# A change to a kernel

A Trainium2 kernel in raw Bass. Each change is traced through the code before it is run; then its result is given, and at the end why.

## The inputs

From the reference program:

~~~python
D_MODEL = 1024
BATCH = 1
SEQ = 256
DEPTH = 1
HEAD_DIM = 64
ROPE_THETA = 500000.0
LN_EPS = 1e-5
NSA_HEADS = 8
NSA_KV_HEADS = 2
CMP_LEN = 32
CMP_STRIDE = 16
CMP_HIDDEN = 128
SEL_BLOCK = 64
SEL_COUNT = 16
WINDOW = 512
NSA_Q_CHUNK = 64
FORCE_BONUS = 1e4
DSA_HEADS = 4
IDX_HEADS = 8
IDX_DIM = 32
DSA_TOPK_MAX = 256
DSA_Q_CHUNK = 128
MEM_HEADS = 4
MEM_LEN = 256
PEER_HEADS = 8
PEER_N_KEYS = 128
PEER_KEY_DIM = 256
PEER_TOPK = 16
PEER_CHUNK = 128
PEER_N_EXPERTS = PEER_N_KEYS * PEER_N_KEYS
DEEPNORM_ALPHA = (2.0 * DEPTH) ** 0.25
DEEPNORM_BETA = (8.0 * DEPTH) ** -0.25
IN_SPLITS = (
    NSA_HEADS * HEAD_DIM,
    6 * NSA_KV_HEADS * HEAD_DIM,
    3 * NSA_HEADS,
    DSA_HEADS * HEAD_DIM,
    2 * HEAD_DIM,
    IDX_HEADS * IDX_DIM,
    IDX_DIM,
    IDX_HEADS,
    MEM_HEADS * HEAD_DIM,
)
IN_WIDTH = sum(IN_SPLITS)
kernel_name = 'hybrid_nsa_dsa_mem_peer_deepnorm'
_drawn_inputs = setup_inputs
def setup_inputs(seed: int = 0) -> dict:
    key = jax.random.key(seed)
    ks = jax.random.split(key, 24)
    f32 = jnp.float32
    d = HEAD_DIM
    nrm = lambda k, shape, s: jax.random.normal(k, shape, f32) * s
    x = nrm(ks[0], (BATCH, SEQ, D_MODEL), 1.0)
    mem = nrm(ks[1], (BATCH, MEM_LEN, D_MODEL), 1.0)
    start = jax.random.randint(ks[2], (BATCH, 1), 0, 2048)
    positions = (start + jnp.arange(SEQ)[None, :]).astype(jnp.int32)
    half = PEER_KEY_DIM // 2
    return {
        'x': x,
        'mem': mem,
        'positions': positions,
        'w_in': nrm(ks[3], (DEPTH, D_MODEL, IN_WIDTH), D_MODEL ** -0.5),
        'nsa_pe_k': nrm(ks[4], (DEPTH, CMP_LEN, d), 0.1),
        'nsa_pe_v': nrm(ks[5], (DEPTH, CMP_LEN, d), 0.1),
        'nsa_cmp_w1_k': nrm(ks[6], (DEPTH, CMP_LEN * d, CMP_HIDDEN), (CMP_LEN * d) ** -0.5),
        'nsa_cmp_w2_k': nrm(ks[7], (DEPTH, CMP_HIDDEN, d), CMP_HIDDEN ** -0.5),
        'nsa_cmp_w1_v': nrm(ks[8], (DEPTH, CMP_LEN * d, CMP_HIDDEN), (CMP_LEN * d) ** -0.5),
        'nsa_cmp_w2_v': nrm(ks[9], (DEPTH, CMP_HIDDEN, d), CMP_HIDDEN ** -0.5),
        'w_mem_kv': nrm(ks[10], (DEPTH, D_MODEL, 2 * MEM_HEADS * d), D_MODEL ** -0.5),
        'w_out': nrm(ks[11], (DEPTH, D_MODEL, D_MODEL), D_MODEL ** -0.5 * DEEPNORM_BETA),
        'ln1_g': 1.0 + nrm(ks[12], (DEPTH, D_MODEL), 0.02),
        'ln1_b': nrm(ks[13], (DEPTH, D_MODEL), 0.02),
        'peer_w_query': nrm(ks[14], (DEPTH, D_MODEL, PEER_HEADS * PEER_KEY_DIM), D_MODEL ** -0.5),
        'peer_sub_keys_1': nrm(ks[15], (DEPTH, PEER_N_KEYS, half), half ** -0.5),
        'peer_sub_keys_2': nrm(ks[16], (DEPTH, PEER_N_KEYS, half), half ** -0.5),
        'peer_u': nrm(ks[17], (DEPTH, PEER_N_EXPERTS, D_MODEL), D_MODEL ** -0.5),
        'peer_v': nrm(ks[18], (DEPTH, PEER_N_EXPERTS, D_MODEL), DEEPNORM_BETA),
        'ln2_g': 1.0 + nrm(ks[19], (DEPTH, D_MODEL), 0.02),
        'ln2_b': nrm(ks[20], (DEPTH, D_MODEL), 0.02),
    }
def setup_inputs(seed=0):
    import zlib
    import numpy as np
    out = dict(_drawn_inputs(seed))
    spreads = {}
    factors = {'nsa_pe_k': 6.483, 'ln2_g': 2.842, 'ln2_b': 2.949}
    for name, (base, spread) in spreads.items():
        noise = np.random.default_rng([zlib.crc32(name.encode()), seed]).standard_normal(out[name].shape)
        drawn = base * np.exp(spread * noise) if base else spread * noise
        out[name] = jnp.asarray(drawn.astype(out[name].dtype))
    for name, factor in factors.items():
        out[name] = (out[name] * factor).astype(out[name].dtype)
    return out
~~~

## The kernel

This version passes the check below. Parts that the changes do not touch are left out, as marked.

~~~python
from contextlib import ExitStack
from itertools import chain
import numpy as np
import concourse.bass as bass
import concourse.mybir as mybir
F32 = mybir.dt.float32
F32R = mybir.dt.float32r
I32 = mybir.dt.int32
U32 = mybir.dt.uint32
ALU = mybir.AluOpType
ACT = mybir.ActivationFunctionType
AX_X = mybir.AxisListType.X
P = 128
D = 1024
S = 256
T = S // P
KD = D // P
HD = 64
SCALE = HD ** -0.5
# ... lines 20 to 25 left out
PH = 8
# ... lines 27 to 37 left out
POOL_HOT = 2
# ... lines 39 to 70 left out
K_ID, K_IOTA, K_TRI, K_CB, K_FREQ = 0, 128, 256, 512, 512 + T * NC
# ... lines 72 to 81 left out
    for at, half in ((0, 8), (8, 4)):
# ... lines 83 to 87 left out
A_X = A_TT + SLOTS * S
A_PT = A_X + 1024
A_CX = A_PT + 1024
# ... lines 91 to 98 left out
RING = 7
# ... lines 100 to 104 left out
A_END = A_EQ + PH * HK * (NLEAD + NCAND)
# ... lines 106 to 108 left out
UNITS = ([(0, kind, g, ALL4) for kind in ("sel", "win") for g in range(2)]
         + [(0, "dsa", 0, EVEN), (0, "dsa", 0, ODD)]
         + [(1, "sel", g, hs) for g in range(2) for hs in PAIRS] + [(1, "win", 0, hs) for hs in PAIRS]
         + [(0, "mem", 0, EVEN), (0, "mem", 0, ODD)]
         + [(1, "win", 1, hs) for hs in PAIRS]
         + [(1, "dsa", 0, EVEN), (1, "dsa", 0, ODD), (1, "mem", 0, EVEN), (1, "mem", 0, ODD)])
NU = len(UNITS)
FIRST1 = 6
# ... lines 117 to 124 stand in the diff
    with ExitStack() as ctx:
        def sb(name, shape, dt=F32):
            return ctx.enter_context(nc.sbuf_tensor(name, shape, dt))
        def sem(name):
            return ctx.enter_context(nc.semaphore(name))
        arena = sb("arena", [P, A_ALL])
        slab_at = nc.sbuf_base
        slab = sb("slab", [P, 4 * 4096 + 128])
# ... lines 133 to 136 left out
        x1hl = nc.alloc_sbuf_tensor_at("x1hl", [P, KD, 2, S], F32R, offset=slab_at + 4 * 12416)
        xs = sb("xs", [P, T, D])
# ... lines 139 to 142 left out
        oh = slab[:, 4096:6144].rearrange("p (b a q n) -> p b a q n", b=2, a=2, q=4)
# ... lines 144 to 150 left out
        ps = ctx.enter_context(nc.psum_tensor("ps", [P, 8, 512], F32))
# ... lines 152 to 157 left out
        def small(n):
            at[0] += n
            assert at[0] <= 8320 - 6144 - K_ALL
            return sm[:, at[0] - n:at[0]]
        posf = small(T)
        ang = small(T * 12).rearrange("p (t f) -> p t f", t=T)
        turns = small(T * 12).rearrange("p (t f) -> p t f", t=T)
        cosv = small(T * 12).rearrange("p (t f) -> p t f", t=T)
        sinv = small(T * 12).rearrange("p (t f) -> p t f", t=T)
        gate = small(T * 24).rearrange("p (t h b) -> p t h b", t=T, b=3)
        iw = small(T * 8).rearrange("p (t h) -> p t h", t=T)
        kcbd = small(32)
        bnst1 = small(T * 12).rearrange("p (t a n) -> p t a n", t=T, a=2)
        mean1 = small(T * 2).rearrange("p (t n) -> p t n", t=T)
# ... lines 172 to 179 stand in the diff
        w2k_sb = gel[:, 1, 0:P]
        w2v_sb = gel[:, 1, P:P + HD]
        qT = gel[:, 0, :].rearrange("p (b t) -> p b t", b=2)
        subk_sb = small(2 * P).rearrange("p (a n) -> p a n", a=2)
# ... lines 184 to 187 left out
        ring = ar(A_RING, RING * 1024).rearrange("p (b n) -> p b n", b=RING)
# ... lines 189 to 204 left out
        TT = ar(A_TT, SLOTS * S).rearrange("p (s t) -> p s t", s=SLOTS)
        xb = [ar(A_X, 512), ar(A_X + 512, 512), ar(A_X2, 512)]
# ... lines 207 to 209 left out
        ocs = [oh[:, 1 - t, :, :, :].rearrange("p a b c -> p (a b c)") for t in range(T)]
        ghk = ar(A_CX, 32)
        ghv = ar(A_CX + 32, 256).rearrange("p (g j b) -> p g j b", g=2, j=4)
        vbd = ar(A_CX + 288, 512).rearrange("p (g j n) -> p g j n", g=2, j=4)
# ... lines 214 to 221 stand in the diff
        IX = ar(A_V + 512, 512).bitcast(U32).rearrange("p (t b k) -> p t b k", t=T, b=2 * PH)
        IF = ar(A_R, 256).rearrange("p (b k) -> p b k", b=2 * PH)
        cand = ar(A_R + 256, PH * NCAND).rearrange("p (h c) -> p h c", h=PH)
        cande = ar(A_R + 656, PH * NCAND).rearrange("p (h c) -> p h c", h=PH)
        tv = ar(A_R + 1056, 128).rearrange("p (h k) -> p h k", h=PH)
        ti = ar(A_R + 1184, 128).bitcast(U32).rearrange("p (h k) -> p h k", h=PH)
        tf = ar(A_R + 1312, 128).rearrange("p (h k) -> p h k", h=PH)
        gs = ar(A_R + 1440, 16)
        ex = ar(A_EX, 768).rearrange("p (t a s) -> p t a s", t=T, a=3)
        te = ar(A_EX + 768, 256).rearrange("p (t h k) -> p t h k", t=T, h=PH)
        eq = [ar(A_EQ, PH * HK * NLEAD), ar(A_EQ + PH * HK * NLEAD, PH * HK * NCAND)]
# ... lines 233 to 238 left out
        l_const, l_pos, l_pe, l_x = sem("l_const"), sem("l_pos"), sem("l_pe"), sem("l_x")
        l_mT, l_wmk, l_wmv, l_wmq = (sem(n) for n in ("l_mT", "l_wmk", "l_wmv", "l_wmq"))
        l_w = [sem(f"l_wtok{n}") for n in range(len(CHUNKS))]
        l_first = [sem(f"l_first{k}") for k in range(KD // 2)]
        l_w1, l_w2, l_wo, l_ln1 = sem("l_w1"), sem("l_w2"), sem("l_wo"), sem("l_ln1")
        l_ring = [sem(f"l_ring{b}") for b in range(RING)]
        l_sk, l_ln2 = sem("l_sk"), sem("l_ln2")
        pe_proj, h_saved = sem("pe_proj"), sem("h_saved")
        pe_memp, mem_saved = sem("pe_memp"), sem("mem_saved")
        dve_chain = sem("dve_chain")
        ang_ready, trig = sem("ang_ready"), sem("trig")
        roped = sem("roped")
        gate_exp = sem("gate_exp")
        pe_tr, tr_saved = sem("pe_tr"), sem("tr_saved")
        flat_ready, pe_hid, hid_act = sem("flat_ready"), sem("pe_hid"), sem("hid_act")
# ... lines 254 to 263 stand in the diff
        topped = sem("topped")
        g_shift, g_exp, route_ready = sem("g_shift"), sem("g_exp"), sem("route_ready")
        pe_rT, rT_saved = sem("pe_rT"), sem("rT_saved")
        n2_ready, oh2_ready = sem("n2_ready"), sem("oh2_ready")
        hot_dist, oh3_ready = sem("hot_dist"), sem("oh3_ready")
        oh_ready, pe_g = sem("oh_ready"), sem("pe_g")
        u_in = [sem(f"u_in{b}") for b in range(UR)]
        v_in = [sem(f"v_in{b}") for b in range(VR)]
        u_hi, u_lo, v_hi, v_lo = sem("u_hi"), sem("u_lo"), sem("v_hi"), sem("v_lo")
        pe_h, gelu_done, pre_gated, gated = sem("pe_h"), sem("gelu_done"), sem("pre_gated"), sem("gated")
        ones_low, ones_high, ones_mid, one_ready = (sem(n) for n in ("ones_low", "ones_high", "ones_mid", "one_ready"))
        a_hi, a_lo, pe_y = sem("a_hi"), sem("a_lo"), sem("pe_y")
        pe_tail, var2, root2 = sem("pe_tail"), sem("var2"), sem("root2")
# ... lines 277 to 282 stand in the diff
            return oh[:, g % 2]
        def gate_bank(g):
            return (2, 3, 6, 7)[g % GB]
# ... lines 286 to 297 left out
        def _(sp):
            for k in range(0, KD, 2):
                sp.dma_start(xT_sb[:, k:k + 2, :], xT[:, k:k + 2, :]).then_inc(l_first[k // 2], 16)
                sp.dma_start(w_t[:, k:k + 2, 0:512], w_tok[:, k:k + 2, 0:512]).then_inc(l_first[k // 2], 16)
            for n, (c0, w) in list(enumerate(CHUNKS))[1:]:
                sp.dma_start(w_t[:, :, c0:c0 + w], w_tok[:, :, c0:c0 + w]).then_inc(l_w[n], 16)
            sp.dma_start(w_mq, w_memq).then_inc(l_wmq, 16)
            sp.dma_start(memT_sb, memT).then_inc(l_mT, 16)
            sp.dma_start(w_mk, w_memk).then_inc(l_wmk, 16)
# ... lines 307 to 313 stand in the diff
                if j >= RING:
                    sp.wait_ge(pe_q, j - RING + 1)
                sp.dma_start(ring[:, j % RING, :], wq[j % (2 * PH)]).then_inc(l_ring[j % RING], 16)
            def load_u(c):
                if c >= UR:
                    sp.wait_ge(pe_h, c - UR + 1)
                sp.dma_start(u_raw(c), uT[c]).then_inc(u_in[c % UR], 16)
            for j in range(RING - 2):
                load_query(j)
# ... lines 323 to 329 stand in the diff
            for c in (0, 1, 4, 5):
                load_u(c)
            for j in range(22, 28):
                load_query(j)
            sp.wait_ge(topped, 1)
            for c in (2, 3):
                load_u(c)
            for j in range(28, 4 * PH):
                load_query(j)
            for c in range(UR, NK):
                load_u(c)
            for c in range(NK):
                if c == 0:
                    sp.wait_ge(pe_g, GN)
                elif 4 <= c < VR:
                    sp.wait_ge(pe_h, (NK - 1, NK, NK - 5, NK - 4)[c - 4])
                elif c >= VR:
                    sp.wait_ge(pe_y, c - VR + 1)
                sp.dma_start(raw[:, v_slot(c), :], pv[c]).then_inc(v_in[c % VR], 16)
            for t in range(T):
                for half in range(2):
                    cs = slice(half * 512, (half + 1) * 512)
                    sp.wait_ge(y_ready, 2 * t + half + 1)
                    sp.dma_start(out[t * P:(t + 1) * P, cs], xs[:, t, cs]).then_inc(stored, 16)
            sp.wait_ge(stored, 32 * T)
        @block.gpsimd
        def _(pool):
# ... lines 357 to 363 left out
            pool.wait_ge(q_saved, 4 * PH)
# ... lines 365 to 369 left out
            def onehots(g):
# ... lines 371 to 374 left out
                for q in range(POOL_HOT):
                    ins = nc.gpsimd.tensor_scalar(hot(g)[:, 0, q, :], iota, n2[:, g % 2, q:q + 1], None, ALU.is_equal)
                ins.then_inc(oh2_ready, 1)
# ... lines 378 to 388 left out
        def _(pe):
            def mm(o, lhsT, rhs, start, stop):
                return nc.tensor.matmul(o, lhsT, rhs, start=start, stop=stop, skip_group_check=True)
# ... lines 392 to 475 left out
            def compress_hidden():
                pe.wait_ge(l_w1, 32)
                for a in range(2):
                    pe.wait_ge(flat_ready, a + 1)
                    for l in range(LP):
                        last = mm(ps[:, 3, 32 * a:32 * a + 2 * NC], w1[:, a, l, :],
# ... lines 482 to 485 left out
            def compress_kv():
                pe.wait_ge(l_w2, 32)
                pe.wait_ge(hid_act, 3)
                mm(ps[:, 3, 64:64 + 2 * NC], w2k_sb, ghk[:, 0:2 * NC], True, True)
                for g in range(2):
                    last = mm(ps[:, 3, 128 + g * HD:128 + (g + 1) * HD],
                              ghv[:, g, :, :].rearrange("p j b -> p (j b)"), w2v_sb, False, True)
                last.then_inc(pe_kv, 1)
            def cmp_scores(t):
# ... lines 495 to 501 stand in the diff
            def cmp_turn(t):
                pe.wait_ge(cp_ready, t + 1)
                for g in range(2):
                    last = nc.tensor.transpose(ps[:, 3, 256 + g * P:256 + (g + 1) * P],
                                               pcp[:, 4 * g:4 * g + 4, :].rearrange("p h b -> p (h b)"), ident)
                last.then_inc(pe_cT, 1)
# ... lines 508 to 517 stand in the diff
                if u == 0:
                    pe.wait_ge(relu_done, 4)
                elif k == "mem":
                    pe.wait_ge(mem_saved, 4)
                elif u == FIRST1:
                    pe.wait_ge(tr_saved, 6)
                if u >= 2:
                    if UNITS[u - 2][1] == "mem":
                        pe.wait_ge(exp_done, u - 1)
                    else:
                        pe.wait_ge(neg_ready, u - 1)
                q0, q1 = t * P, (t + 1) * P
                for i, j in enumerate(heads):
                    if k in ("sel", "win"):
                        r = slice(64 * g, 64 * g + 64)
                        ops = (TT[r, NQ + j, q0:q1], TT[r, KS if k == "sel" else KW, 0:w])
                    elif k == "dsa":
                        r = slice(64 * (j % 2), 64 * (j % 2) + 64)
                        ops = (TT[r, DQ + j // 2, q0:q1], TT[r, KDD, 0:w])
                    else:
                        r = slice(64 * (j % 2), 64 * (j % 2) + 64)
                        ops = (mq[r, 0, j // 2, q0:q1], mq[r, 1, j // 2, :])
                    last = mm(ps[:, u % 2, i * w:(i + 1) * w], *ops, i == 0, True)
                last.then_inc(pe_s, 1)
# ... lines 542 to 548 stand in the diff
                last.then_inc(pe_pT, 1)
            def outputs(u):
                t, k, g, heads = UNITS[u]
                nb = width(t, k) // P
# ... lines 553 to 562 stand in the diff
                            v = h[:, b, C_VS + g * HD:C_VS + (g + 1) * HD]
                        elif k == "win":
                            v = h[:, b, C_VW + g * HD:C_VW + (g + 1) * HD]
                        elif k == "dsa":
                            v = h[:, b, C_VD:C_VD + HD]
                        else:
                            v = mq[:, 2, b, j * HD:(j + 1) * HD]
                        if k in ("sel", "win"):
                            o = ps[:, 6, (4 * g + j) * HD:(4 * g + j + 1) * HD]
# ... lines 572 to 585 stand in the diff
                                               ocs[t][:, (4 * part + i) * P:(4 * part + i + 1) * P], ident)
                last.then_inc(pe_pT, 1)
            def mix(t):
                parts = (1, 0) if t == 0 else (0, 1)
# ... lines 590 to 592 left out
                else:
                    pe.wait_ge(exp_done, NU)
                for part in parts:
                    pe.wait_ge(pT_saved, nth("o", t, part) + 1)
                    for half in range(2):
                        for k in range(4 * part, 4 * part + 4):
                            first, final = (part, k % 4) == (parts[0], 0), (part, k % 4) == (parts[1], 3)
                            last = mm(ps[:, 4 * (1 - t) + half, :], oT[t][:, k * P:(k + 1) * P],
                                      w_o[:, k, half * 512:(half + 1) * 512], first, final)
                            if final:
                                last.then_inc(pe_mix, 1)
                            yield
            def turn_x1(t):
                pe.wait_ge(x1_ready, t + 1)
                for part in range(2):
                    pe.wait_ge(pT_saved, nth("x", t, part))
                    for i in range(4):
                        last = nc.tensor.transpose(ps[:, 2, i * P:(i + 1) * P],
                                                   xs[:, t, (4 * part + i) * P:(4 * part + i + 1) * P], ident)
                    last.then_inc(pe_pT, 1)
            def subkey_scores(j):
                pe.wait_ge(q_saved, j + 1)
                if j >= 1:
                    pe.wait_ge(sk_saved, j)
                mm(ps[:, 3, 0:P], qT[:, j % 2, :], subk_sb[:, j % 2, :], True, True).then_inc(pe_sk, 1)
            def query(j):
# ... lines 619 to 625 stand in the diff
                if j >= 2:
                    pe.wait_ge(q_saved, j - 1)
                for k in range(KD):
                    last = mm(ps[:, 4 + j % 2, 0:P], ring[:, j % RING, k * P:(k + 1) * P], x1T[t][:, k, :],
                              k == 0, k == KD - 1)
                last.then_inc(pe_q, 1)
                if j >= 1:
                    subkey_scores(j - 1)
# ... lines 634 to 666 left out
            for u in range(FIRST1, NU):
# ... lines 668 to 698 left out
                if u == 12:
                    cmp_scores(0)
                if u == 16:
# ... lines 702 to 715 stand in the diff
                query(j)
            subkey_scores(4 * PH - 1)
            def expert_in(c):
# ... lines 719 to 721 left out
                for k in range(KD):
                    ks = slice(k * P, (k + 1) * P)
                    ws = ((hi[:, c % UH, ks], 0), (hi[:, c % UH, ks], 1), (u_rest_of(c)[:, ks], 0))
                    for m, (w, part) in enumerate(ws):
                        last = mm(ps[:, c % 2, 0:S], w, x1hl[:, k, part, :], k == 0 and m == 0,
# ... lines 727 to 775 left out
        def _(act):
# ... lines 777 to 779 left out
            def save_projection(t, n):
# ... lines 781 to 783 left out
                nc.scalar.copy(h[:, t, c0:c0 + w], ps[:, 4 + i % 2, 0:w]).then_inc(h_saved, 1)
# ... lines 785 to 788 left out
            def save_memory(m):
                act.wait_ge(pe_memp, m + 1)
                nc.scalar.copy(mq[:, m // 2, m % 2, :], ps[:, 4 + m % 2, 0:S]).then_inc(mem_saved, 1)
            def save_tokens(t, q):
                act.wait_ge(pe_tr, t * 4 + q + 1)
                v = ps[:, q if t == 0 else 3, :].rearrange("p (s n) -> p s n", s=4)
                if q < 3:
                    nc.scalar.copy(TT[:, 4 * q:4 * q + 4, t * P:(t + 1) * P], v).then_inc(tr_saved, 1)
                else:
                    nc.scalar.copy(TT[0:64, 12:16, t * P:(t + 1) * P], v[0:64])
                    if t == 0:
                        nc.scalar.copy(TT[64:128, 12:16, 0:P - 1], v[64:128, :, 1:P]).then_inc(tr_saved, 1)
                    else:
                        nc.scalar.copy(TT[64:128, 12:16, P - 1:2 * P - 1], v[64:128]).then_inc(tr_saved, 1)
# ... lines 803 to 808 left out
            def compress_gelu():
# ... lines 810 to 812 left out
                for g in range(2):
                    nc.scalar.activation(ghv[:, g, :, 0:NC],
                                         ps[:, 3, 32 + g * NC:32 + (g + 1) * NC].unsqueeze(1).to_broadcast([P, 4, NC]),
                                         ACT.Gelu).then_inc(hid_act, 1)
            def cmp_exp(t):
                act.wait_ge(cx_ready, t + 1)
                nc.scalar.activation(pc, pc, ACT.Exp, scale=SCALE).then_inc(cx_exp, 1)
            def save_cmp(t):
                act.wait_ge(pe_cT, t + 1)
                nc.scalar.copy(pcT[:, t, :, :], ps[:, 3, 256:512].rearrange("p (g s) -> p g s", g=2)
                               ).then_inc(cT_saved, 1)
            def exps(u):
                t, k, g, heads = UNITS[u]
# ... lines 826 to 835 stand in the diff
                n = len(heads) * width(t, k)
                act.wait_ge(pe_pT, nth("u", u) + 1)
# ... lines 838 to 846 stand in the diff
            def root(t):
                act.wait_ge(var1, t + 1)
                nc.scalar.activation(lnst[:, t, 4:5], mean1[:, t, 1:2], ACT.Sqrt, bias=lnst[:, t, 7:8]).then_inc(root1, 1)
            def save_x1_turn(t):
                for part in range(2):
                    act.wait_ge(pe_pT, nth("x", t, part) + 1)
                    nc.scalar.copy(x1T[t][:, 4 * part:4 * part + 4, :],
                                   ps[:, 2, :].rearrange("p (k n) -> p k n", k=4)).then_inc(pT_saved, 1)
            def save_scores(j):
                act.wait_ge(pe_sk, j + 1)
                nc.scalar.copy(sc[j // (2 * PH)][:, j % (2 * PH), :], ps[:, 3, 0:P]).then_inc(sk_saved, 1)
            def save_query(j):
                act.wait_ge(pe_q, j + 1)
                if j >= 2:
                    act.wait_ge(pe_sk, j - 1)
                nc.scalar.copy(qT[:, j % 2, :], ps[:, 4 + j % 2, 0:P]).then_inc(q_saved, 1)
                if j >= 1:
                    save_scores(j - 1)
            def u_split(c):
# ... lines 866 to 868 left out
                nc.scalar.copy(hi[:, c % UH, :], u_raw(c)).then_inc(u_hi, 1)
# ... lines 870 to 879 left out
            for u in range(FIRST1):
# ... lines 881 to 884 left out
                    save_projection(1, 3)
                elif u == 3:
                    save_memory(0)
# ... lines 888 to 894 stand in the diff
                    save_tokens(1, 3)
                    exps(6)
                    exps(7)
            for u in range(FIRST1, NU):
# ... lines 899 to 905 left out
                if u + 2 < NU:
# ... lines 907 to 909 left out
                if u == 9:
                    compress_gelu()
                if u == 12:
# ... lines 913 to 919 stand in the diff
                    save_out_turn(0, 0)
                    cmp_exp(1)
                if u == 17:
# ... lines 923 to 936 stand in the diff
                    save_x1_turn(1)
                if j in FIRST_HI:
                    u_split(FIRST_HI.index(j))
                save_query(j)
            save_scores(4 * PH - 1)
            def gelu(c):
                act.wait_ge(pe_h, c + 1)
                if c < N0:
                    nc.scalar.activation(arena[:, c * S:(c + 1) * S], ps[:, c % 2, 0:S], ACT.Gelu).then_inc(gelu_done, 1)
                else:
                    if c >= N0 + 2:
                        act.wait_ge(gated, c - N0 - 1)
                    nc.scalar.activation(gel[:, c % 2, :], ps[:, c % 2, 0:S], ACT.Gelu).then_inc(gelu_done, 1)
# ... lines 950 to 958 left out
            def onehot(g):
                nc.scalar.activation(dist[:, g % 2, :], iota, ACT.Abs, scale=-1.0,
                                     bias=slotT[:, 1, 4 * g + POOL_HOT:4 * g + POOL_HOT + 1]).then_inc(hot_dist, 1)
# ... lines 962 to 966 left out
            def fill_ones(part):
# ... lines 968 to 971 left out
                nc.scalar.copy(arena[:, at:at + n], one.to_broadcast([P, n])).then_inc(ones_mid, 1)
            def v_split(c):
# ... lines 974 to 978 left out
                nc.scalar.copy(hi[:, v_hi_slot(c), :], raw[:, v_slot(c), :]).then_inc(v_hi, 1)
# ... lines 980 to 1000 left out
            for t in range(T):
                act.wait_ge(var2, t + 1)
                nc.scalar.activation(lnst[:, t, 4:5], mean2[:, t, 1:2], ACT.Sqrt, bias=lnst[:, t, 7:8]).then_inc(root2, 1)
        @block.vector
        def _(dve):
            v = nc.vector
            count = [0]
            def did(ins):
                count[0] += 1
                ins.then_inc(dve_chain, 1)
            def settle():
                dve.wait_ge(dve_chain, count[0])
# ... lines 1013 to 1036 left out
            v.tensor_scalar(turns, turns, 0.0, None, ALU.add).then_inc(ang_ready, 1)
# ... lines 1038 to 1044 left out
            def rope(t):
                dve.wait_ge(h_saved, DONE[t])
                jobs = []
                for c0, heads, hd, f0, r0 in ((0, N64, HD, 0, 0), (C_IQ, N32, IDX_D, 8, 608)):
                    half = hd // 8
                    hv = h[:, t, c0:c0 + heads * hd].rearrange("p (h d) -> p h d", h=heads)
                    x1, x2 = hv[:, :, 0:half], hv[:, :, half:2 * half]
                    cs = cosv[:, t, f0:f0 + half].unsqueeze(1).to_broadcast([P, heads, half])
# ... lines 1053 to 1083 left out
            def index_sum(t):
                w = width(t, "idx")
                tri = kc[:, K_TRI + S - w:K_TRI + S]
                for n, i in enumerate((0, 4, 1, 5, 2, 6, 3, 7)):
# ... lines 1088 to 1090 left out
                    v.scalar_tensor_tensor(out=score[:, t, 0:w], in0=rl[t][:, i % 4, i // 4, :],
                                           scalar=iw[:, t, i:i + 1], in1=tri if n == 0 else score[:, t, 0:w],
                                           op0=ALU.mult, op1=ALU.add).then_inc(idx_read, 1)
# ... lines 1094 to 1106 left out
            def compress_input():
                dve.wait_ge(l_pe, 16)
                dve.wait_ge(tr_saved, 8)
                for a in range(2):
                    s0 = KC if a == 0 else VC
                    for g in range(2):
                        src = bass.AP(TT.tensor, TT[:, s0 + g, :].offset, [list(TT.ap[0]), [2, LP], [CMP_STRIDE, NC]])
                        ins = v.tensor_tensor(flat[:, a, :, g, :], src,
                                              pe_sb[:, a, :].unsqueeze(2).to_broadcast([P, LP, NC]), ALU.add)
                    ins.then_inc(flat_ready, 1)
            def compress_save():
# ... lines 1118 to 1120 left out
                for g in range(2):
                    for j in range(4):
                        r = slice(32 * j, 32 * j + 32)
                        ins = v.tensor_copy(vbd[r, g, j, :], ps[r, 3, 128 + g * HD:128 + (g + 1) * HD])
                ins.then_inc(kv_saved, 1)
# ... lines 1126 to 1138 left out
            def cmp_probs(t):
# ... lines 1140 to 1144 left out
                did(v.reciprocal(cmax, cmax))
                settle()
                did(v.tensor_tensor(cmax, cmax, gate[:, t, :, 0], ALU.mult))
                settle()
                if t:
                    dve.wait_ge(pe_cT, t)
                v.tensor_tensor(pcp[:, :, 0:NC], pc, cmax.unsqueeze(2).to_broadcast([P, 8, NC]), ALU.mult
                                ).then_inc(cp_ready, 1)
            def maxima(u):
                t, k, g, heads = UNITS[u]
                w = width(t, k)
# ... lines 1156 to 1162 stand in the diff
                    bias = dbias[:, t, 0:w] if k == "dsa" else kc[:, K_TRI + S - w:K_TRI + S]
# ... lines 1164 to 1186 stand in the diff
                    dve.wait_ge(pe_mix, 2 * t + half + 1)
                    did(v.scalar_tensor_tensor(out=xs[:, t, cs], in0=xs[:, t, cs], scalar=ALPHA,
                                               in1=ps[:, 4 * (1 - t) + half, :], op0=ALU.mult, op1=ALU.add))
                    settle()
                    did(v.bn_stats(bnst1[:, t, half, :], xs[:, t, cs]))
                settle()
                v.bn_aggr(mean1[:, t, :], bnst1[:, t, :, :]).then_inc(var1, 1)
            def norm_centre(t):
                dve.wait_ge(var1, t + 1)
                for half in range(2):
                    cs = slice(half * 512, (half + 1) * 512)
                    did(v.scalar_tensor_tensor(out=xs[:, t, cs], in0=xs[:, t, cs], scalar=mean1[:, t, 0:1],
                                               in1=ln_sb[:, 0, cs], op0=ALU.subtract, op1=ALU.mult))
            def norm_scale(t):
# ... lines 1201 to 1203 left out
                for half in range(2):
                    cs = slice(half * 512, (half + 1) * 512)
                    ins = v.scalar_tensor_tensor(out=xs[:, t, cs], in0=xs[:, t, cs], scalar=lnst[:, t, 5:6],
                                                 in1=ln_sb[:, 1, cs], op0=ALU.mult, op1=ALU.add)
                ins.then_inc(x1_ready, 1)
# ... lines 1209 to 1239 left out
            def subkey_tops(t, b, fills):
                dve.wait_ge(sk_saved, 2 * PH * t + b + 2)
# ... lines 1242 to 1244 left out
            index_sum(0)
            maxima(0)
            maxima(1)
# ... lines 1248 to 1254 stand in the diff
                    for _ in range(3):
# ... lines 1256 to 1268 stand in the diff
                    maxima(u + 2)
                if u == 6:
                    compress_input()
                if u == 7:
                    index_sum(1)
# ... lines 1274 to 1298 stand in the diff
            split_x1(0)
            for b in range(0, 10, 2):
                subkey_tops(0, b, 0)
            def route(t):
# ... lines 1303 to 1308 left out
                did(v.tensor_scalar(i1, i1, float(NK), None, ALU.mult))
# ... lines 1310 to 1321 left out
                v.tensor_tensor(te[:, t], tv, tv[:, :, 0:1].to_broadcast([P, PH, TK]), ALU.subtract).then_inc(g_shift, 1)
# ... lines 1323 to 1357 left out
            v.tensor_scalar(lnst[:, 0, 6:7], lnst[:, 0, 7:8], 0.0, None, ALU.add).then_inc(topped, 1)
# ... lines 1359 to 1371 left out
            def onehots(g):
                if g >= 2:
                    dve.wait_ge(pe_g, g - 1)
                for q in range(4):
# ... lines 1376 to 1378 left out
                    ins = v.tensor_scalar(hot(g)[:, 1, q, :], iota, slotT[:, 0, tok], slotT[:, 2, tok],
                                          ALU.is_equal, ALU.mult)
                ins.then_inc(oh_ready, 1)
# ... lines 1382 to 1393 left out
            def block_gate(c, groups):
# ... lines 1395 to 1400 left out
                v.tensor_tensor(a, gel[:, c % 2, :], a, ALU.mult).then_inc(gated, 1)
# ... lines 1402 to 1443 left out
            for t in range(T):
                for half in range(2):
                    cs = slice(half * 512, (half + 1) * 512)
                    dve.wait_ge(pe_tail, 1 if t == 0 else 2 + half)
# ... lines 1448 to 1454 left out
                for half in range(2):
                    cs = slice(half * 512, (half + 1) * 512)
# ... lines 1457 to 1462 left out
                    v.scalar_tensor_tensor(out=xs[:, t, cs], in0=xs[:, t, cs], scalar=lnst[:, t, 5:6],
                                           in1=ln2_sb[:, 1, cs], op0=ALU.mult, op1=ALU.add).then_inc(y_ready, 1)
# ... lines 1465 to 1504 left out
~~~

## The check

Each version is built for the chip and then run in the instruction-level simulator with its race detector on. The run must end, and the outputs must be finite and agree with the reference within bounds. A version can fail by a data race, a semaphore race, a deadlock, NaN or inf, wrong values, a read of memory that it has not written, or a refusal by the build. The simulator fills memory that was never written with NaN and refuses most reads of bytes that still belong to an earlier tile.

## Change 1, to the kernel above

~~~diff
--- before.py
+++ after.py
@@ -117,8 +117,8 @@
 MEM0 = 12
 DSA1 = 16
 TURNS = ([("u", u) for u in range(15)] + [("o", 0, 1), ("u", 15), ("u", 16), ("o", 0, 0)]
-         + [("u", u) for u in range(17, NU)] + [("x", 0, 0), ("x", 0, 1)]
-         + [("o", 1, 0), ("o", 1, 1), ("x", 1, 0), ("x", 1, 1)])
+         + [("u", u) for u in range(17, NU)] + [("o", 1, 0), ("o", 1, 1)]
+         + [("x", 0, 0), ("x", 0, 1), ("x", 1, 0), ("x", 1, 1)])
 FIRST_HI = (22, 23, 26)
 def peer_layer_kernel(nc, x, xT, memT, positions, w_tok, w_memq, w_memk, w_memv, w1k, w1v, w2k, w2v, peT,
                       w_out, ln1, wq, subk, uT, pv, ln2, consts, out):
@@ -172,8 +172,8 @@
         cmax = small(8)
         gmax = small(16)
         gneg = small(16)
-        gden = small(16)
-        grec = small(16)
+        gden = small(T * 24).rearrange("p (t n) -> p t n", t=T)
+        grec = small(T * 24).rearrange("p (t n) -> p t n", t=T)
         gcoef = small(16)
         slotT = small(3 * S).rearrange("p (a t) -> p a t", a=3)
         pe_sb = small(2 * LP).rearrange("p (a l) -> p a l", a=2)
@@ -214,8 +214,8 @@
         pc = ar(A_CX + 800, 120).rearrange("p (h b) -> p h b", h=8)
         pcp = ar(A_CX + 920, 256).rearrange("p (h b) -> p h b", h=8)
         pcT = ar(A_CX + 1176, 512).rearrange("p (t g s) -> p t g s", t=T, g=2)
-        score = oh[:, 0, 0, :, :].rearrange("p a b -> p (a b)").rearrange("p (t s) -> p t s", t=T)
-        dbias = oh[:, 0, 1, :, :].rearrange("p a b -> p (a b)").rearrange("p (t s) -> p t s", t=T)
+        score = xs[:, 1, 0:512].rearrange("p (t s) -> p t s", t=T)
+        dbias = xs[:, 1, 512:1024].rearrange("p (t s) -> p t s", t=T)
         top8 = gcoef[:, 0:8]
         x1T = [ar(A_XT0, 1024).rearrange("p (k t) -> p k t", k=KD), ar(A_XT1, 1024).rearrange("p (k t) -> p k t", k=KD)]
         V = ar(A_V, 512).rearrange("p (t b k) -> p t b k", t=T, b=2 * PH)
@@ -254,10 +254,10 @@
         pad_zero, pe_kv, kv_saved = sem("pad_zero"), sem("pe_kv"), sem("kv_saved")
         pe_idx, relu_done, idx_read = sem("pe_idx"), sem("relu_done"), sem("idx_read")
         pe_cs, cx_ready, cx_exp, cp_ready = sem("pe_cs"), sem("cx_ready"), sem("cx_exp"), sem("cp_ready")
-        pe_cT, cT_saved, pe_co = sem("pe_cT"), sem("cT_saved"), sem("pe_co")
-        pe_s, neg_ready, exp_done, prob_ready = sem("pe_s"), sem("neg_ready"), sem("exp_done"), sem("prob_ready")
+        pe_cT, cT_saved, pe_co, cmp_added = sem("pe_cT"), sem("cT_saved"), sem("pe_co"), sem("cmp_added")
+        pe_s, neg_ready, exp_done = sem("pe_s"), sem("neg_ready"), sem("exp_done")
         pe_pT, pT_saved, pe_pv = sem("pe_pT"), sem("pT_saved"), sem("pe_pv")
-        o_saved, o_final, pe_mix = sem("o_saved"), sem("o_final"), sem("pe_mix")
+        nsa_scaled, pair_scaled, pe_mix = sem("nsa_scaled"), sem("pair_scaled"), sem("pe_mix")
         var1, root1 = sem("var1"), sem("root1")
         x1_ready, x1_split = sem("x1_ready"), sem("x1_split")
         pe_q, q_saved, pe_sk, sk_saved = sem("pe_q"), sem("q_saved"), sem("pe_sk"), sem("sk_saved")
@@ -277,6 +277,12 @@
         y_ready, stored = sem("y_ready"), sem("stored")
         def width(t, k):
             return MEM if k == "mem" else P * (t + 1)
+        def sums(u):
+            t, k, g, heads = UNITS[u]
+            c = {"sel": 4 * g, "win": 8 + 4 * g, "dsa": 16, "mem": 20}[k]
+            return [gden[:, t, c + j:c + j + 1] for j in heads]
+        def last_of(t, k):
+            return max(u for u in range(NU) if UNITS[u][0] == t and UNITS[u][1] == k)
         def nth(*event):
             return TURNS.index(event)
         def hot(g):
@@ -307,7 +313,7 @@
             sp.dma_start(w_mv, w_memv).then_inc(l_wmv, 16)
             sp.dma_start(w1[:, 0], w1k).then_inc(l_w1, 16)
             sp.dma_start(w1[:, 1], w1v).then_inc(l_w1, 16)
-            sp.dma_start(xs[:, :, :], x).then_inc(l_x, 16)
+            sp.dma_start(xs[:, 0, :], x[:, 0, :]).then_inc(l_x, 16)
             sp.wait_ge(pe_proj, T * len(CHUNKS))
             sp.dma_start(w_o, w_out).then_inc(l_wo, 16)
             def load_query(j):
@@ -323,7 +329,11 @@
             sp.wait_ge(pe_hid, 2)
             sp.dma_start(ln_sb, ln1.partition_broadcast(P)).then_inc(l_ln1, 16)
             sp.wait_ge(idx_read, 16)
-            for j in range(RING - 2, 22):
+            for j in range(RING - 2, RING):
+                load_query(j)
+            sp.wait_ge(neg_ready, last_of(1, "dsa") + 1)
+            sp.dma_start(xs[:, 1, :], x[:, 1, :]).then_inc(l_x, 16)
+            for j in range(RING, 22):
                 load_query(j)
             sp.wait_ge(pe_mix, 2 * T)
             sp.wait_ge(x1_ready, 2)
@@ -495,7 +505,7 @@
                 if t == 0:
                     pe.wait_ge(kv_saved, 1)
                 else:
-                    pe.wait_ge(o_final, 1)
+                    pe.wait_ge(cmp_added, 1)
                 for j in range(4):
                     last = mm(ps[:, 3, j * 32:(j + 1) * 32], TT[:, NQ + j, t * P:(t + 1) * P], kcbd, j == 0, True)
                 last.then_inc(pe_cs, 1)
@@ -508,10 +518,9 @@
             def cmp_out(t):
                 pe.wait_ge(cT_saved, t + 1)
                 for g in range(2):
-                    last = mm(ps[:, 3 if t == 0 else 6, g * S:(g + 1) * S], pcT[:, t, g, :],
-                              vbd[:, g, :, :].rearrange("p j n -> p (j n)"), t == 0 and g == 0, True)
-                if t == 0:
-                    last.then_inc(pe_co, 1)
+                    last = mm(ps[:, 3, g * S:(g + 1) * S], pcT[:, t, g, :],
+                              vbd[:, g, :, :].rearrange("p j n -> p (j n)"), g == 0, True)
+                last.then_inc(pe_co, 1)
             def scores(u):
                 t, k, g, heads = UNITS[u]
                 w = width(t, k)
@@ -542,7 +551,7 @@
             def turn(u):
                 t, k, g, heads = UNITS[u]
                 n = len(heads) * width(t, k) // P
-                pe.wait_ge(prob_ready, u + 1)
+                pe.wait_ge(exp_done, u + 1)
                 pe.wait_ge(pT_saved, nth("u", u))
                 for b in range(n):
                     last = nc.tensor.transpose(ps[:, 2, b * P:(b + 1) * P], xb[u % 3][:, b * P:(b + 1) * P], ident)
@@ -553,10 +562,10 @@
                 pe.wait_ge(pT_saved, nth("u", u) + 1)
                 if u == MEM0:
                     pe.wait_ge(mem_saved, 6)
-                if u == FIRST1:
-                    pe.wait_ge(o_saved, 1)
+                if k in ("sel", "win") and g == 0 and heads[0] == 0 and u:
+                    pe.wait_ge(nsa_scaled, 2 * t + (k == "win"))
                 if u == DSA1:
-                    pe.wait_ge(o_saved, 2)
+                    pe.wait_ge(pair_scaled, 1)
                 for i, j in enumerate(heads):
                     for b in range(nb):
                         if k == "sel":
@@ -572,14 +581,15 @@
                         else:
                             c0 = (0 if k == "dsa" else S) + j * HD
                             o = ps[:, 7, c0:c0 + HD]
-                        first = (k == "sel" and g == 0 or k == "dsa") and j == 0 and b == 0
+                        first = (k in ("sel", "win") and g == 0 or k == "dsa") and j == 0 and b == 0
                         n = i * nb + b
                         last = mm(o, PT[:, u % 2, n * P:(n + 1) * P], v, first, True)
                 last.then_inc(pe_pv, 1)
             def turn_out(t, part):
-                if t == 0 and part == 0:
-                    pe.wait_ge(o_final, 1)
-                pe.wait_ge(o_saved, 2 * t + 1 + part)
+                if part == 0:
+                    pe.wait_ge(cmp_added, t + 1)
+                else:
+                    pe.wait_ge(pair_scaled, t + 1)
                 pe.wait_ge(pT_saved, nth("o", t, part))
                 for i in range(4):
                     last = nc.tensor.transpose(ps[:, 2, i * P:(i + 1) * P],
@@ -619,7 +629,7 @@
                 t = j // (2 * PH)
                 if j == 0:
                     pe.wait_ge(l_sk, 16)
-                    pe.wait_ge(cT_saved, T)
+                    pe.wait_ge(cmp_added, T)
                 if j % (2 * PH) == 0:
                     pe.wait_ge(pT_saved, nth("x", t, 1) + 1)
                 pe.wait_ge(l_ring[j % RING], (j // RING + 1) * 16)
@@ -702,14 +712,12 @@
                     cmp_scores(1)
                 if u == 17:
                     advance(mix0, 4)
-            turn_x1(0)
-            query(0)
             turn_out(1, 0)
-            query(1)
             turn_out(1, 1)
             for _ in mix(1):
                 pass
-            for j in range(2, 2 * PH):
+            turn_x1(0)
+            for j in range(2 * PH):
                 query(j)
             turn_x1(1)
             for j in range(2 * PH, 4 * PH):
@@ -826,10 +834,10 @@
                 w = width(t, k)
                 act.wait_ge(neg_ready, u + 1)
                 for i in range(len(heads)):
-                    c = 4 * (u % 2) + i
+                    c = 4 * (u % 4) + i
                     o = xb[u % 3][:, i * w:(i + 1) * w]
                     ins = nc.scalar.activation(o, ps[:, u % 2, i * w:(i + 1) * w] if k == "mem" else o, ACT.Exp,
-                                               bias=gneg[:, c:c + 1], scale=SCALE, accum_out=gden[:, c:c + 1])
+                                               bias=gneg[:, c:c + 1], scale=SCALE, accum_out=sums(u)[i])
                 ins.then_inc(exp_done, 1)
             def save_turn(u):
                 t, k, g, heads = UNITS[u]
@@ -838,9 +846,6 @@
                 if u >= 2:
                     act.wait_ge(pe_pv, u - 1)
                 nc.scalar.copy(PT[:, u % 2, 0:n], ps[:, 2, 0:n]).then_inc(pT_saved, 1)
-            def save_o(t, half):
-                act.wait_ge(pe_pv, (4, MEM0 + 2)[half] if t == 0 else NU)
-                nc.scalar.copy(ocs[t][:, half * 512:(half + 1) * 512], ps[:, 6 + half, :]).then_inc(o_saved, 1)
             def save_out_turn(t, part):
                 act.wait_ge(pe_pT, nth("o", t, part) + 1)
                 nc.scalar.copy(oT[t][:, part * 512:(part + 1) * 512], ps[:, 2, :]).then_inc(pT_saved, 1)
@@ -888,7 +893,6 @@
                 elif u == 4:
                     save_tokens(1, 0)
                     save_tokens(1, 1)
-                    save_o(0, 0)
                 elif u == 5:
                     save_tokens(1, 2)
                     save_memory(1)
@@ -913,7 +917,6 @@
                     cmp_exp(0)
                 if u == 13:
                     save_cmp(0)
-                    save_o(0, 1)
                 if u == 14:
                     save_out_turn(0, 1)
                 if u == 16:
@@ -923,14 +926,10 @@
                     save_cmp(1)
                 if u == 19:
                     root(0)
+            save_out_turn(1, 0)
+            save_out_turn(1, 1)
             save_x1_turn(0)
-            save_o(1, 0)
-            save_o(1, 1)
-            save_query(0)
-            save_out_turn(1, 0)
-            save_query(1)
-            save_out_turn(1, 1)
-            for j in range(2, 4 * PH):
+            for j in range(4 * PH):
                 if j == 10:
                     root(1)
                 if j == 2 * PH:
@@ -1156,7 +1155,7 @@
                 dve.wait_ge(pe_s, u + 1)
                 if u >= 3:
                     dve.wait_ge(pe_pT, nth("u", u - 3) + 1)
-                c = slice(4 * (u % 2), 4 * (u % 2) + len(heads))
+                c = slice(4 * (u % 4), 4 * (u % 4) + len(heads))
                 if k == "mem":
                     did(v.tensor_reduce(gmax[:, c], ps[:, u % 2, :].rearrange("p (h s) -> p h s", h=2), AX_X, ALU.max))
                 else:
@@ -1164,23 +1163,40 @@
                     for i in range(len(heads)):
                         did(v.tensor_tensor_reduce(out=xb[u % 3][:, i * w:(i + 1) * w], in0=ps[:, u % 2, i * w:(i + 1) * w],
                                                    in1=bias, scale=1.0, scalar=TAKEN, op0=ALU.add, op1=ALU.max,
-                                                   accum_out=gmax[:, 4 * (u % 2) + i:4 * (u % 2) + i + 1]))
+                                                   accum_out=gmax[:, 4 * (u % 4) + i:4 * (u % 4) + i + 1]))
                 settle()
                 v.tensor_scalar(gneg[:, c], gmax[:, c], -SCALE, None, ALU.mult).then_inc(neg_ready, 1)
-            def normalise(u):
-                t, k, g, heads = UNITS[u]
-                w = width(t, k)
-                n = len(heads)
-                c = slice(4 * (u % 2), 4 * (u % 2) + n)
-                dve.wait_ge(exp_done, u + 1)
-                did(v.reciprocal(grec[:, c], gden[:, c]))
-                settle()
-                if k in ("sel", "win"):
-                    did(v.tensor_tensor(grec[:, c], grec[:, c],
-                                        gate[:, t, 4 * g + heads[0]:4 * g + heads[0] + n, 1 if k == "sel" else 2], ALU.mult))
+            def weights(t, k):
+                dve.wait_ge(exp_done, last_of(t, k) + 1)
+                c = {"sel": slice(0, 8), "win": slice(8, 16), "mem": slice(16, 24)}[k]
+                did(v.reciprocal(grec[:, t, c], gden[:, t, c]))
+                settle()
+                if k != "mem":
+                    did(v.tensor_tensor(grec[:, t, c], grec[:, t, c], gate[:, t, :, 1 if k == "sel" else 2], ALU.mult))
                     settle()
-                p = xb[u % 3][:, 0:n * w].rearrange("p (h s) -> p h s", h=n)
-                v.tensor_tensor(p, p, grec[:, c].unsqueeze(2).to_broadcast([P, n, w]), ALU.mult).then_inc(prob_ready, 1)
+            def scale_selected(t):
+                dve.wait_ge(pe_pv, last_of(t, "sel") + 1)
+                v.tensor_tensor(ocs[t][:, 0:512].rearrange("p (h d) -> p h d", h=8),
+                                ps[:, 6, :].rearrange("p (h d) -> p h d", h=8),
+                                grec[:, t, 0:8].unsqueeze(2).to_broadcast([P, 8, HD]), ALU.mult).then_inc(nsa_scaled, 1)
+            def add_window(t):
+                dve.wait_ge(pe_pv, last_of(t, "win") + 1)
+                dve.wait_ge(nsa_scaled, 2 * t + 1)
+                for hh in range(8):
+                    cs = slice(hh * HD, (hh + 1) * HD)
+                    ins = v.scalar_tensor_tensor(out=ocs[t][:, cs], in0=ps[:, 6, cs], scalar=grec[:, t, 8 + hh:9 + hh],
+                                                 in1=ocs[t][:, cs], op0=ALU.mult, op1=ALU.add)
+                ins.then_inc(nsa_scaled, 1)
+            def add_compressed(t):
+                dve.wait_ge(nsa_scaled, 2 * t + 2)
+                dve.wait_ge(pe_co, t + 1)
+                v.tensor_tensor(ocs[t][:, 0:512], ps[:, 3, :], ocs[t][:, 0:512], ALU.add).then_inc(cmp_added, 1)
+                dve.wait_ge(cmp_added, t + 1)
+            def scale_pair(t):
+                dve.wait_ge(pe_pv, last_of(t, "mem") + 1)
+                v.tensor_tensor(ocs[t][:, 512:1024].rearrange("p (h d) -> p h d", h=8),
+                                ps[:, 7, :].rearrange("p (h d) -> p h d", h=8),
+                                grec[:, t, 16:24].unsqueeze(2).to_broadcast([P, 8, HD]), ALU.mult).then_inc(pair_scaled, 1)
             def norm_sum(t):
                 for half in range(2):
                     cs = slice(half * 512, (half + 1) * 512)
@@ -1248,7 +1264,6 @@
             index_round(0)
             index_round(0)
             for u in range(FIRST1):
-                normalise(u)
                 if u + 2 < FIRST1:
                     maxima(u + 2)
                 if u < 2:
@@ -1256,13 +1271,17 @@
                         index_round(0)
                 if u == 1:
                     index_bias(0)
+                    weights(0, "sel")
+                    scale_selected(0)
                 if u == 2:
                     rope(1)
+                if u == 3:
+                    weights(0, "win")
+                    add_window(0)
                 if u == 5:
                     maxima(6)
                     maxima(7)
             for u in range(FIRST1, NU):
-                normalise(u)
                 if u == 13:
                     index_bias(1)
                 if u + 2 < NU:
@@ -1274,25 +1293,36 @@
                 if 8 <= u <= 11:
                     index_round(1)
                     index_round(1)
+                if u == 9:
+                    weights(1, "sel")
+                    scale_selected(1)
                 if u == 11:
                     compress_save()
                 if u == 12:
                     cmp_shift(0)
                     cmp_probs(0)
+                if u == 13:
+                    weights(0, "mem")
+                    scale_pair(0)
                 if u == 14:
-                    dve.wait_ge(o_saved, 1)
-                    dve.wait_ge(pe_co, 1)
-                    v.tensor_tensor(ocs[0][:, 0:512], ps[:, 3, :], ocs[0][:, 0:512], ALU.add).then_inc(o_final, 1)
+                    add_compressed(0)
+                if u == 15:
+                    weights(1, "win")
+                    add_window(1)
                 if u == 16:
                     cmp_shift(1)
                     cmp_probs(1)
                 if u == 18:
+                    add_compressed(1)
+                if u == 19:
+                    weights(1, "mem")
+                    scale_pair(1)
                     dve.wait_ge(l_x, 16)
                     dve.wait_ge(l_ln1, 16)
                     norm_sum(0)
                     norm_centre(0)
-                if u == 19:
                     norm_scale(0)
+            dve.wait_ge(l_x, 32)
             norm_sum(1)
             norm_centre(1)
             norm_scale(1)
~~~

### Trace

1. Hunks in diff order.
 - `TURNS`: the two `("o", 1, ·)` events now precede `("x", 0, ·)`.
 - `gden`, `grec`: 16 to 48 columns each, with one column per tile and head.
 - `score`, `dbias`: moved from `oh[:, 0]` to `xs[:, 1, :]`.
 - Semaphores: `prob_ready`, `o_saved`, `o_final` go; `cmp_added`, `nsa_scaled`, `pair_scaled` come.
 - Helpers `sums`, `last_of`.
 - SP: x is loaded in two halves, both on `l_x`; the second waits `neg_ready`.
 - `cmp_scores(1)` waits `cmp_added`; `cmp_out(1)` moves from bank 6 to bank 3.
 - `turn` waits `exp_done`; `outputs` waits `nsa_scaled` or `pair_scaled`, and "win" now starts its own group.
 - `turn_out`, `query` waits and the PE tail order change.
 - ACT: `accum_out=sums(u)[i]`, slots `u % 4`, `save_o` gone, tail reordered.
 - DVE: `normalise` is replaced by scaling after the product, and the norm of tile 0 moves to u = 19.

2. Unit numbers. t=0 sel 0,1; win 2,3; dsa 4,5. t=1 sel 6–9; win 10,11. t=0 mem 12,13. t=1 win 14,15; dsa 16,17; mem 18,19. So `last_of` gives sel 1/9, win 3/15, dsa 5/17, mem 13/19.

3. `small` growth is 64 columns, 256 bytes per partition. The assert's total needs unseen lines, so it is not formed. The semaphore count is unchanged: three out, three in.

4. Do the removed `exp_done` waits leave `gneg` exposed? `maxima(u)` writes slot `u % 4`, last read by `exps(u-4)`. It waits `pe_pT, nth("u", u - 3) + 1`, and `turn(u-3)` waits `exp_done, u - 2`, which covers `exps(u-4)`. For u=4, that is turn(1) after `exp_done` 2. `xb[u % 3]` is covered by the same wait. A mem unit writes `xb` in `exps`, after `neg_ready`. Both buffers are ordered.

5. Bank 6 between PE and DVE. `nsa_scaled` rises to 1 (sel 0), 2 (win 0), 3 (sel 1), 4 (win 1). PE waits `2 * t + (k == "win")`: unit 2 waits 1, unit 6 waits 2, unit 10 waits 3. DVE reads after `pe_pv` 2, 4, 10 and 16. Each read lies between the last matmul of one group and the first of the next, provided `PAIRS[0]` begins with head 0. The start matmul of a win group clears the bank's bits only after the selected sum has been copied out, so nothing accumulates onto it.

6. Bank 7: `scale_pair(0)` waits `pe_pv` 14 and unit 16 waits `pair_scaled, 1`. `scale_pair(1)` waits `pe_pv` 20 and `turn_out(1, 1)` waits 2. No later bank-7 write is printed before that.

7. Bank 3: `cmp_scores(1)` waits `cmp_added, 1`, after the DVE add reads it. `cmp_out(1)` waits `cT_saved` 2, so the ACT read of columns 256:512 is over. `query(0)` waits `cmp_added, T` before any subkey product. `cmp_out` fills 2 × 256 columns with a start on g=0, and `pe_co` reaches 1 and 2 as waited.

8. Weights. sel columns `4*g+j`, win `8+4*g+j`, dsa `16+j`, mem `20+j`; `grec[:, t, 16:24]` meets bank 7, where dsa is at 0 and mem at 256. `gate[:, t, :, 1]` has eight heads in the order `4*g+j`. `weights(·, "mem")` waits for units 13 or 19, which follow the dsa units. Scaling after the product is algebraically the same, since each row's factor is per query and head. Every new VectorE instruction has one PSUM tensor input, which the Trainium skill's PSUM page allows. Each reciprocal is followed by `settle()`, and the same-engine sum on `ocs` waits on `nsa_scaled`.

9. Can the new waits form a cycle? At u=1 DVE runs `maxima(3)` before `scale_selected(0)`, so PE has `neg_ready` 4 and can reach `outputs(1)`. At u=9 `maxima(11)` is done first; at u=13 `maxima(15)`. At u=18 all maxima are done, and `add_compressed(1)` needs only PE and `save_cmp(1)`. At u=19 `scale_pair(1)` needs `save_turn(19)`. TURNS puts `("o", 0, 0)` directly after unit 16 and ACT saves it inside u=16, so saves run in their own iteration, ahead of `root(0)`. The PE loop body is left out; no cycle appears in the printed lines.

10. Tail: ACT saves o10, o11, x00, x01 at positions 22–25; PE issues the same order. `mix(1)` waits for o10 and o11 and uses banks 0 and 1 after `exp_done, NU`. `root(1)` at j=10 needs `var1` 2, which needs `pe_mix` 4, issued before the queries. Consistent.

11. `ocs[0]` is slab columns 5120–6143. `scale_selected(0)` now writes it at DVE u=1, where ACT wrote it at u=4. What else occupies that part of the slab is left out, so nothing is concluded.

12. `score` and `dbias` in `xs[:, 1]`: the last `dbias` reader is `maxima(17)`, which raises `neg_ready` to 18. SP waits `last_of(1, "dsa") + 1` = 18 before `sp.dma_start(xs[:, 1, :], x[:, 1, :])`. DVE waits `l_x, 32` before `norm_sum(1)`. The bytes of tile 1 are ordered.

13. What does the wait for tile 0 prove? Both loads end in `.then_inc(l_x, 16)`. DVE's first printed wait is `dve.wait_ge(l_x, 16)` at u=19. `maxima(17)` runs at u=15, so the second load may be issued well before that wait.

14. Does anything make the second load follow the first's completion? Between them SP waits `pe_proj`, `pe_hid`, `idx_read` and `neg_ready`. None of the printed waits leads back to `l_x`: the first half is needed only in `norm_sum(0)`. Both are on SP's queue, but the Trainium skill's DMA page says completion is not FIFO per issuing engine, and that two DMAs in flight on one semaphore can fill each other's count. So if the first load is still in flight at DVE's wait, 16 can be, say, 15 increments of the first load and one of the second, while one engine's share of `xs[:, 0, :]` has not landed.

15. Comparison with the other loads: `l_ring[j % RING]` reuses a semaphore only after `pe_q`, which follows consumption of the earlier load. `l_w1` carries two loads but is waited at 32. `l_x` is the only printed load semaphore waited at a partial total with the second load possibly outstanding.

16. Weighing. Bank handovers, turn order and weights close on printed waits. The suspected fault left is `dve.wait_ge(l_x, 16)`, which increments of either load can meet if both are in flight. In time the first half would normally have landed long before, so values would likely be right; the objection is to the unordered increments. The forecast is a semaphore race on `l_x`. The remaining doubt is whether the detector takes one queue's loads as ordered; the early write of `ocs[0]` is a lesser, unseen risk.

Verdict before the run: it fails with a semaphore race (chance of passing: 36 in 100).

### Result

The version passed the check.

## Why change 1 passed

A near version failed with a data race:

~~~text
RaceCondition: Single-core race (core 0)
WRITE(slab) without proper synchronization with prior op READ(slab) which is Activation instruction #19, but this WRITE is only synchronized with Activation instructions through #18.
Prior Instruction I-7738 : ACT Activation wait:S[neg_ready]>=1 out=[dt.float32@arena_set+20480:[[32768, 128], [1, 128]], dt.float32@slab_set+6960:[[16512, 128], [1, 1]]] in=[dt.float32@arena_set+20480:[[32768, 128], [1, 128]], dt.float32@slab_set+6944:[[16512, 128], [1, 1]], 0.125, 0] func=ActivationFunctionType.Exp 
[cut]
~~~

From that version to this one (the hunks that bear on the fault; 4 others are left out):

~~~diff
--- before.py
+++ after.py
@@ -837,5 +835,5 @@
                 act.wait_ge(neg_ready, u + 1)
                 for i in range(len(heads)):
-                    c = 4 * (u % 2) + i
+                    c = 4 * (u % 4) + i
                     o = xb[u % 3][:, i * w:(i + 1) * w]
                     ins = nc.scalar.activation(o, ps[:, u % 2, i * w:(i + 1) * w] if k == "mem" else o, ACT.Exp,
@@ -1160,5 +1156,5 @@
                 if u >= 3:
                     dve.wait_ge(pe_pT, nth("u", u - 3) + 1)
-                c = slice(4 * (u % 2), 4 * (u % 2) + len(heads))
+                c = slice(4 * (u % 4), 4 * (u % 4) + len(heads))
                 if k == "mem":
                     did(v.tensor_reduce(gmax[:, c], ps[:, u % 2, :].rearrange("p (h s) -> p h s", h=2), AX_X, ALU.max))
@@ -1168,5 +1164,5 @@
                         did(v.tensor_tensor_reduce(out=xb[u % 3][:, i * w:(i + 1) * w], in0=ps[:, u % 2, i * w:(i + 1) * w],
                                                    in1=bias, scale=1.0, scalar=TAKEN, op0=ALU.add, op1=ALU.max,
-                                                   accum_out=gmax[:, 4 * (u % 2) + i:4 * (u % 2) + i + 1]))
+                                                   accum_out=gmax[:, 4 * (u % 4) + i:4 * (u % 4) + i + 1]))
                 settle()
                 v.tensor_scalar(gneg[:, c], gmax[:, c], -SCALE, None, ALU.mult).then_inc(neg_ready, 1)
~~~

The fragile place is `gneg`. Removing `normalise` takes away `dve.wait_ge(exp_done, u + 1)`, which in the old kernel put `exps(0)` ahead of DVE's `maxima(2)`. What remains in `maxima` is `dve.wait_ge(pe_pT, nth("u", u - 3) + 1)`, only for `u >= 3`. Since `turn(u-3)` waits `exp_done` at u-2, that proves `exps` finished through unit u-3.

With `c = slice(4 * (u % 4), ...)` the slot written was last read by `exps(u-4)`, so the wait covers it. The first reuse is `maxima(4)`: it waits for turn 1, which waits `exp_done` 2.

The near version had `u % 2`. There `maxima(2)` rewrites slot 0 with no turn wait at all. In the printed lines `scores(2)` waits only `neg_ready`, so they give no order after `exps(0)` through `pe_s`. The PE loop that places `turn(0)` is left out, but the message says that the write is not ordered after this read. The message's read, `slab_set+6944` under `neg_ready` >= 1 with scale 0.125, is unit 0's `gneg` bias. The writer is not printed. It is likely the `v.tensor_scalar(gneg[:, c], ...)` of `maxima(2)`. `gden`, at +6960, is not slotted by unit.

The rule comes from code and message: a rewrite must be ordered after the last read.

The trace in hindsight. Step 16 went wrong as a forecast. It took both loads to be possibly outstanding at `dve.wait_ge(l_x, 16)`. The trace itself doubted whether the detector orders one queue's loads, yet rested the verdict on that. The pass shows that the checker accepted this wait; it does not show why.

The Trainium skill's DMA page says completion is not FIFO per issuing engine, and that two DMAs in flight sharing one semaphore can fill each other's count. The passing version has the partial wait.

Step 4 reached the real risk and closed it correctly, although it never asked what `u % 2` would have broken. The numbers in steps 2, 5, 10 and 12 recount correctly. Step 8 overstates one point: the reciprocals and gate products in `weights` have no PSUM input, so the new VectorE instructions have at most one, not each one.

To carry over. When a stage is removed whose wait also protected slotted scalars, compare the slot count with how far back the remaining wait reaches. Treat a partial wait on a semaphore shared by two loads from one queue as a concern when both can be in flight at the wait.
